# A change to a kernel

A Trainium2 kernel in raw Bass. Each change is traced through the code before it is run; then its result is given, and at the end why.

## The inputs

From the reference program:

~~~python
D_MODEL = 1024
BATCH = 1
SEQ = 256
DEPTH = 2
N_MIXERS = 2
N_A_LAYERS = (DEPTH + 1) // 2
N_B_LAYERS = DEPTH // 2
GLA_HEADS = 4
GLA_DK = (D_MODEL // 2) // GLA_HEADS
GLA_DV = D_MODEL // GLA_HEADS
GLA_GATE_RANK = 16
GLA_GATE_NORM = 16.0
GLA_CHUNK = 64
GLA_QK = GLA_HEADS * GLA_DK
GLA_V = GLA_HEADS * GLA_DV
GLA_IN = 2 * GLA_QK + 2 * GLA_V + 2 * GLA_GATE_RANK
DIFF_HEADS = 8
DIFF_DH = D_MODEL // DIFF_HEADS // 2
DIFF_QK = DIFF_HEADS * 2 * DIFF_DH
DIFF_V = DIFF_HEADS * 2 * DIFF_DH
DIFF_IN = 2 * DIFF_QK + DIFF_V
Q_BLOCK = 128
REL_BUCKETS = 32
REL_MAX_DIST = 128
D_FF = 2816
EPS = 1e-6
DEPTH_2 = 1
CTX_LEN = 256
GRID_W = 64
ATT_HEADS = 8
ATT_KV_HEADS = 2
ATT_GROUP = ATT_HEADS // ATT_KV_HEADS
ATT_HEAD_DIM = 64
WINDOW = 128
ATT_BLOCK = 128
ROPE_BASE = 10000.0
ROPE_AXIS_DIM = ATT_HEAD_DIM // 2
ML_HEADS = 4
ML_V_DIM = 128
ML_QK_DIM = 64
ML_CHUNK = 64
ML_CONV = 3
ATT_WIDTH = ATT_HEADS * ATT_HEAD_DIM
ATT_KV_WIDTH = ATT_KV_HEADS * ATT_HEAD_DIM
def setup_inputs(seed=0):
    out = dict(first_inputs(seed))
    for name, value in second_inputs(seed + 1).items():
        if name != "x":
            out[name + "_2"] = value
    return out
def setup_inputs(seed=0):
    import zlib
    import numpy as np
    out = dict(_drawn_inputs(seed))
    spreads = {}
    factors = {'gla_o_norm_g': 4.17,
     'diff_qk_norm_g': 4.176,
     'diff_subln_g': 6.499,
     'g_pre_mix_2': 5.955,
     'attn_sink_2': 8.0,
     'g_mlstm_out_2': 36.857,
     'g_post_mix_2': 18.347,
     'g_pre_ffn_2': 10.892,
     'g_post_ffn_2': 19.326}
    for name, (base, spread) in spreads.items():
        noise = np.random.default_rng([zlib.crc32(name.encode()), seed]).standard_normal(out[name].shape)
        drawn = base * np.exp(spread * noise) if base else spread * noise
        out[name] = __import__('jax').numpy.asarray(drawn.astype(out[name].dtype))
    for name, factor in factors.items():
        out[name] = (out[name] * factor).astype(out[name].dtype)
    return out
~~~

## The kernel

This version passes the check below. Parts that the changes do not touch are left out, as marked.

~~~python
from contextlib import ExitStack
import numpy as np
import concourse.bass as bass
from concourse import mybir
F32 = mybir.dt.float32
F32R = mybir.dt.float32r
U8 = mybir.dt.uint8
ALU = mybir.AluOpType
ACT = mybir.ActivationFunctionType
AX = mybir.AxisListType
P = 128
S = 256
D = 1024
KT = D // P
TT = S // P
FF = 2816
EPS = 1e-6
UC = 256
# ... lines 19 to 21 left out
GH, GDK, GDV, GRANK = 4, 128, 256, 16
# ... lines 23 to 25 left out
AH, AKV, AHD, ATG = 8, 2, 64, 4
# ... lines 27 to 42 left out
def build_blocks(nc, A, C, out, stages=ALL_STAGES, scratch=None):
# ... lines 44 to 53 left out
    with ctx:
# ... lines 55 to 57 left out
        def sem(name):
            if name not in sems:
                sems[name] = ctx.enter_context(nc.semaphore(name))
            return sems[name]
# ... lines 62 to 65 left out
        h_hi, h_lo = h_both[:, :, 0, :], h_both[:, :, 1, :]
# ... lines 67 to 71 left out
        ident = sb("ident", [P, P])
# ... lines 73 to 100 left out
        acc = ctx.enter_context(nc.psum_tensor("acc", [P, TT, D], F32))
        banks = ctx.enter_context(nc.psum_tensor("banks", [P, 4, 512], F32))
        bank = [banks[:, n, :] for n in range(4)]
# ... lines 104 to 111 left out
        def load_rows_of_pairs(sp, u, rows):
            slot = u % RING
            sp.wait_ge(sem("unit_split"), u - RING + 1)
# ... lines 115 to 117 left out
        def load_unit(sp, u, source):
            slot = u % RING
            if u >= RING:
                sp.wait_ge(sem("unit_split"), u - RING + 1)
# ... lines 122 to 124 left out
        def split_hi(eng, u):
            slot = u % RING
            eng.wait_ge(sem(f"unit_landed{slot}"), landed(u))
            if u >= RING:
                eng.wait_ge(sem("unit_used"), u - RING + 1)
            eng.activation(w_hi[:, slot, :], w_raw[:, slot, :], ACT.Copy).then_inc(sem("unit_hi"), 1)
        def split_lo(eng, u):
            slot = u % RING
            eng.wait_ge(sem("unit_hi"), u + 1)
            eng.tensor_tensor(w_lo[:, slot, :], w_raw[:, slot, :], w_hi[:, slot, :].bitcast(F32),
                              ALU.subtract).then_inc(sem("unit_split"), 1)
# ... lines 136 to 142 left out
        def transposed_columns(pe, u, outs, tok, n_tok, h_wait=None, col0=0):
            pe.wait_ge(sem("unit_split"), u + 1)
            hi, lo = as_columns(w_hi, u), as_columns(w_lo, u)
            for ct, o in enumerate(outs):
                c = slice(col0 + ct * P, col0 + (ct + 1) * P)
                for k in range(KT):
                    if h_wait is not None and ct == 0:
                        pe.wait_ge(sem("h_ready"), h_wait + k + 1)
# ... lines 151 to 154 left out
        def natural_columns(pe, u, outs, tok, h_wait=None, n_cols=UC):
            pe.wait_ge(sem("unit_split"), u + 1)
            hi, lo = as_columns(w_hi, u), as_columns(w_lo, u)
            for t, o in enumerate(outs):
                r = slice(tok + t * P, tok + (t + 1) * P)
                for k in range(KT):
                    if h_wait is not None and k % 2 == 0:
                        pe.wait_ge(sem("h_ready"), h_wait + t * KT + k + 2)
# ... lines 163 to 165 left out
        def row_quarter(pe, u, left, t, half, first, last):
            hi, lo = as_rows(w_hi, u), as_rows(w_lo, u)
            c, r = slice(half * 512, half * 512 + 512), slice(t * P, (t + 1) * P)
            for k in range(2):
                a = left(k)
                for n, (x, w) in enumerate(((a[0], hi), (a[0], lo), (a[1], hi))):
                    mm = pe.matmul(acc[:, t, c], x[:, r], w[:, k, c], start=first and k + n == 0,
                                   stop=last and k + n == 3)
            return mm
        def add_rows(pe, u, left, first):
            pe.wait_ge(sem("unit_split"), u + 1)
            for t in range(TT):
                for half in range(2):
                    mm = row_quarter(pe, u, left, t, half, first, False)
            mm.then_inc(sem("unit_used"), 1)
        def last_rows(pe, name, left, ready):
            u = base[name] + n_stage_units(name) - 2
            following = next_stage(name)
            ready(0)
            pe.wait_ge(sem("unit_split"), u + 1)
            for half in range(2):
                row_quarter(pe, u, left(0), 0, half, False, False)
            ready(1)
            pe.wait_ge(sem("unit_split"), u + 2)
            for half in range(2):
                row_quarter(pe, u + 1, left(1), 0, half, False, True).then_inc(sem("quarter_summed"), 1)
            row_quarter(pe, u, left(0), 1, 0, False, False)
            row_quarter(pe, u, left(0), 1, 1, False, False).then_inc(sem("unit_used"), 1)
            row_quarter(pe, u + 1, left(1), 1, 0, False, True).then_inc(sem("quarter_summed"), 1)
            if following and name not in POST_STAGES:
                norm_turn(pe, following, 0)
            row_quarter(pe, u + 1, left(1), 1, 1, False, True).then_inc(sem("unit_used"), 1)
            if following and name in POST_STAGES:
                norm_turn(pe, following, 0)
                keep_warm(pe, 20)
# ... lines 201 to 207 left out
        def h_ready_before(name):
            return sum({"gla": 3 * KT, "diff": 3 * KT, "mix": 4 * KT}.get(n, 2 * KT) for n in stages[:index[name]])
# ... lines 210 to 231 left out
        def norm_low(dve, name, t, pairs):
            _, n, h0, tok, g, mod = stage_norm(name)
            c = slice(tok + t * P, tok + (t + 1) * P)
            for pair in pairs:
                dve.wait_ge(sem("h_hi_ready"), h0 + t * KT + 2 * pair + 2)
                for k in (2 * pair, 2 * pair + 1):
                    if mod is None:
                        dve.scalar_tensor_tensor(h_lo[:, k, c], norm_place(t, k), g(k), h_hi[:, k, c].bitcast(F32),
                                                 ALU.mult, ALU.subtract).then_inc(sem("h_ready"), 1)
# ... lines 241 to 243 left out
                if mod is not None:
                    ks = slice(2 * pair, 2 * pair + 2)
                    dve.wait_ge(sem("h_full_ready"), KT + 2 * KT * (mods_before(n) - 1) + t * KT + 2 * pair + 2)
                    dve.tensor_tensor(h_lo[:, ks, c], h_full[:, ks, t * P:(t + 1) * P], h_hi[:, ks, c].bitcast(F32),
                                      ALU.subtract).then_inc(sem("h_ready"), 2)
# ... lines 249 to 263 left out
        def norm_high(eng, name, t, pairs):
            _, _, _, tok, g, mod = stage_norm(name)
            for pair in pairs:
                eng.wait_ge(sem("norm_turned"), norm_turned(name, t, pair))
                for k in (2 * pair, 2 * pair + 1):
                    out_ = h_hi[:, k, tok + t * P:tok + (t + 1) * P]
                    if mod is None:
                        eng.activation(out_, norm_place(t, k), ACT.Copy, scale=g(k)).then_inc(sem("h_hi_ready"), 1)
                    else:
                        eng.activation(out_, norm_place(t, k), ACT.Identity, bias=mod[:, 1, k:k + 1],
                                       scale=mod[:, 0, k:k + 1]).then_inc(sem("h_hi_ready"), 1)
# ... lines 275 to 290 left out
        def norm_turn(pe, name, t):
            h0 = stage_norm(name)[2]
            for k in range(KT):
                if k % 4 == 0:
                    pe.wait_ge(sem("norm_scaled"), 4 * stage_norm(name)[1] + 2 * t + k // 4 + 1)
                if t and k in (4, 6):
                    pe.wait_ge(sem("h_ready"), h0 + k + 2)
                pe.transpose(norm_place(t, k), xn[:, t, k * P:(k + 1) * P], ident[:, :]).then_inc(sem("norm_turned"), 1)
# ... lines 299 to 349 left out
        def ffn_scalar(eng, name):
# ... lines 351 to 353 left out
            for i in range(NI):
                if i == 0:
                    split_hi(eng, ffn_unit(name, 1, "gate"))
                eng.wait_ge(sem("unit_used"), ffn_unit(name, i, "gate") + 1)
                if i + steps > 0:
                    eng.wait_ge(sem("act_ready"), i + steps)
                eng.activation(silu_tiles, summands(GATE)[1], ACT.Copy).then_inc(sem("gate_low"), 1)
# ... lines 361 to 364 left out
                if i < NI - 1:
                    eng.wait_ge(sem("unit_used"), ffn_unit(name, i, "up") + 1)
                    if i + steps > 0:
                        eng.wait_ge(sem("act_lo_ready"), i + steps)
                    eng.activation(act_tiles, summands(UP)[1], ACT.Copy).then_inc(sem("up_low"), 1)
                    split_hi(eng, ffn_unit(name, i + 1, "up"))
                eng.wait_ge(sem("act_ready"), i + steps + 1)
                if i >= 1 and not act_apart(name, i):
                    eng.wait_ge(sem("unit_used"), ffn_unit(name, i - 1, "down") + 1)
                eng.activation(act_pair(name, i)[0], act_tiles, ACT.Copy).then_inc(sem("act_hi_ready"), 1)
# ... lines 375 to 385 left out
        def ffn_vector(eng, name):
# ... lines 387 to 389 left out
            for i in range(NI):
# ... lines 391 to 405 left out
                else:
                    eng.wait_ge(sem("unit_used"), ffn_unit(name, i, "up") + 1)
# ... lines 408 to 413 left out
                hi, lo = act_pair(name, i)
                eng.tensor_tensor(lo, act_tiles, hi.bitcast(F32), ALU.subtract).then_inc(sem("act_lo_ready"), 1)
# ... lines 416 to 437 left out
        def residual(eng, name, t, half, scale):
            if (t, half) == (TT - 1, 1):
                eng.wait_ge(sem("unit_used"), base[name] + n_stage_units(name))
# ... lines 441 to 445 left out
        def ffn_tensor(pe, name):
            steps = index_ffn[name] * NI
            h0 = h_ready_before(name)
            def first_columns():
# ... lines 450 to 452 left out
                def high(side, t, k):
                    w, c = as_columns(w_hi, units[side]), slice(t * P, (t + 1) * P)
                    for ct, o in enumerate(outs(side)):
                        pe.matmul(o[:, :, c], w[:, k, ct * P:(ct + 1) * P], h_both[:, k, :, S + t * P:S + (t + 1) * P],
                                  start=t + k == 0, stop=False)
# ... lines 458 to 460 left out
                for k in range(ahead):
                    if k % 2 == 0:
                        pe.wait_ge(sem("h_ready"), h0 + k + 2)
# ... lines 464 to 474 left out
                for k in range(KT):
                    if k % 2 == 0:
                        pe.wait_ge(sem("h_ready"), h0 + KT + k + 2)
                    for side in range(2):
                        high(side, 1, k)
                for side, u in enumerate(units):
                    pe.wait_ge(sem("unit_split"), u + 1)
# ... lines 482 to 486 left out
                    last.then_inc(sem("unit_used"), 1)
            def hidden_columns(u, at):
                hi, lo = as_columns(w_hi, u), as_columns(w_lo, u)
                t = slice(S, 2 * S)
                outs = [banks[:, at + ct, :].rearrange("p (a b) -> p a b", a=2) for ct in range(2)]
                def high(ct, k):
                    return pe.matmul(outs[ct], hi[:, k, ct * P:(ct + 1) * P], h_both[:, k, :, t], start=k == 0,
                                     stop=k == KT - 1)
# ... lines 495 to 498 left out
                pe.wait_ge(sem("unit_split"), u + 1)
# ... lines 500 to 505 left out
            def hidden_tiles(i):
                hi, lo = act_pair(name, i)
# ... lines 508 to 513 left out
            for i in range(1, NI):
                pe.wait_ge(sem("gate_summed"), steps + i)
                hidden_columns(ffn_unit(name, i, "gate"), GATE).then_inc(sem("unit_used"), 1)
# ... lines 517 to 519 left out
                if i < NI - 1:
                    hidden_columns(ffn_unit(name, i, "up"), UP).then_inc(sem("unit_used"), 1)
# ... lines 522 to 525 left out
                else:
                    transposed_columns(pe, ffn_unit(name, i, "up"), [bank[UP][:, 0:S], bank[UP + 1][:, 0:S]], S, S)\
                        .then_inc(sem("unit_used"), 1)
# ... lines 529 to 531 left out
            def ready(n):
                pe.wait_ge(sem("act_lo_ready"), steps + NI - 1 + n)
                if n == 0 and with_ada and name in ADA_STAGES[1:]:
                    pe.wait_ge(sem("gate_summed"), steps + NI)
                    ada_fold_tensor(pe, ADA_STAGES.index(name))
# ... lines 537 to 543 left out
        N_GLA_IN = 13
        GLA_COPIES = ("gate0_0", "gate0_1", "lr", "q0", "q1", "k0", "k1", "value0_0", "value0_1", "value1_0", "value1_1",
                      "gate1_0", "gate1_1")
        def gla_has(what):
            return GLA_COPIES.index(what) + 1
# ... lines 549 to 552 left out
        gla_queries_back, gla_queries = (region(QUERIES_AT + n * GH * S, GH * S) for n in range(2))
        gla_keys, gla_keys_back = (region(KEYS_AT + n * GH * S, GH * S) for n in range(2))
        gla_keys_joined = region(9216, GH * S)
        gla_abs = region(6144, 2, GH * S)
        gla_q = region(8192, GH, S)
        gla_k = region(KEYS_AT, GH, S)
# ... lines 559 to 561 left out
        gla_s = region(14336, 2, 2, GH * P)
# ... lines 563 to 565 left out
        gla_o = region(2048, TT, D)
        gla_junk = region(6144, TT, D)
        def gla_totals(d, level):
            n = GH * S >> level
            return region(TOTALS_AT + 2 * GH * S * d + 2 * (GH * S - n), n)
        def gla_halves(at, m, h, t):
            start = arena[:, at + h * S + t * P:at + h * S + (t + 1) * P]
            return bass.AP(start.tensor, start.offset, [[arena_cols, P], [2 * m, P // (2 * m)], [m + GH * S, 2], [1, m]])
        def gla_sync(sp, name):
# ... lines 575 to 587 left out
            for n in range(4):
                load_unit(sp, u + N_GLA_IN + n, wo[:, n])
# ... lines 590 to 596 left out
        def gla_scalar(eng, name):
            u = base[name]
            def used(n):
                eng.wait_ge(sem("unit_used"), gla_unit_done(n))
# ... lines 601 to 605 left out
            def gate_tile(pair, t):
                pair_done(pair, t)
                dst = gla_g1[:, t, :] if pair else gla_gates[t][:, :]
                eng.activation(dst, pair_bank(pair)[t], ACT.Silu).then_inc(sem("gla_copied"), 1)
            def value_tile(pair, t):
                pair_done(pair, t)
                c = slice((pair - 1) * 2 * UC, pair * 2 * UC)
                eng.activation(gla_v[:, t, c], pair_bank(pair)[t], ACT.Copy).then_inc(sem("gla_copied"), 1)
            def copied(n):
                used(n)
                b = bank[3 - (n - GLA_LR) % 2]
                if n == GLA_LR:
                    eng.activation(gla_lr[0:32, :], b[96:128, 0:S], ACT.Copy).then_inc(sem("gla_copied"), 1)
# ... lines 619 to 623 left out
                if not queries:
                    eng.activation(gla_keys_back[:, c], b[:, :], ACT.Copy)
                eng.activation(dst[:, c], b[:, :], ACT.Copy, scale=(GDK ** -0.5 if queries else 1.0))\
                    .then_inc(sem("gla_copied"), 1)
            def joined(level):
                eng.wait_ge(sem("gla_keys_doubled"), level)
                m = 1 << level
                for b, weighted in ((0, gla_keys), (1, gla_keys_back)):
                    c = slice(b * m, (b + 1) * m)
                    last = eng.activation(gla_blocks(gla_keys_joined, m)[:, :, c], gla_blocks(weighted, m)[:, :, c], ACT.Copy)
                last.then_inc(sem("gla_joined"), 1)
            split_hi(eng, u + 2)
            gate_tile(0, 0)
            split_hi(eng, u + 3)
            gate_tile(0, 1)
            split_hi(eng, u + 4)
            copied(GLA_LR)
            split_hi(eng, u + 5)
# ... lines 642 to 648 left out
            split_hi(eng, u + 6)
            for d in range(2):
                eng.wait_ge(sem("gla_abs"), 4 * d + 4)
                eng.activation(gla_abs[:, d, :], gla_abs[:, d, :], ACT.Exp, scale=-1.0).then_inc(sem("gla_exp"), 1)
# ... lines 653 to 656 left out
            split_hi(eng, u + 7)
            for d in range(2):
                eng.wait_ge(sem("gla_log_decay"), d + 1)
                eng.activation(gla_totals(d, 0), gla_la[:, d, :], ACT.Exp, scale=1.0 / GNORM)\
                    .then_inc(sem("gla_decay"), 1)
            copied(GLA_K)
            split_hi(eng, u + 8)
            copied(GLA_K + 1)
            split_hi(eng, u + 9)
            joined(1)
            split_hi(eng, u + 10)
# ... lines 668 to 670 left out
            split_hi(eng, u + 11)
            value_tile(1, 1)
            joined(4)
            split_hi(eng, u + 12)
            joined(5)
            value_tile(2, 0)
            joined(6)
            split_hi(eng, u + 13)
            value_tile(2, 1)
            split_hi(eng, u + 14)
            gate_tile(3, 0)
            for t in range(TT):
                for h in range(GH):
                    if h % 2 == 0:
                        eng.wait_ge(sem("gla_out"), 2 * t + h // 2 + 1)
                    n = GH * t + h
# ... lines 687 to 704 stand in the diff
                m = 1 << level
                eng.wait_ge(sem("gla_scores"), level + 1)
                eng.wait_ge(sem("gla_totals"), 2 * level)
                def half(weighted, d, b):
                    totals = gla_totals(d, level).rearrange("p (n b) -> p n b", b=2)
                    part = gla_blocks(weighted, m)[:, :, b * m:(b + 1) * m]
                    other = totals[:, :, 1 - b:2 - b].broadcast_to([P, GH * S // (2 * m), m])
                    return eng.tensor_tensor(part, part, other, ALU.mult)
                half(gla_keys, 0, 0)
                half(gla_keys_back, 1, 1).then_inc(sem("gla_keys_doubled"), 1)
                half(gla_queries, 0, 1)
                half(gla_queries_back, 1, 0).then_inc(sem("gla_weighted"), 1)
            def kept(level):
                if level < GLEVELS - 1:
                    eng.wait_ge(sem("gla_scores"), level + 1)
                    for t in range(TT):
                        eng.wait_ge(sem("gla_kept"), 2 * level + t + 1)
                        eng.copy_predicated(gla_s[:, t, t, :].rearrange("p (h i) -> p h i", h=GH),
                                            level_mask[:, level:level + 1, :].broadcast_to([P, GH, P]),
                                            acc_bank[2 * (level % 2) + t].rearrange("p (h i) -> p h i", h=GH))\
# ... lines 725 to 740 left out
            for d in range(2):
                eng.wait_ge(sem("gla_softplus"), d + 1)
                eng.wait_ge(sem("gla_min"), 4 * d + 4)
                eng.tensor_tensor(gla_la[:, d, :], gla_la[:, d, :], gla_abs[:, d, :], ALU.subtract)\
                    .then_inc(sem("gla_log_decay"), 1)
            split_lo(eng, u + 7)
            eng.wait_ge(sem("gla_copied"), gla_has("q1"))
# ... lines 748 to 752 left out
            split_lo(eng, u + 8)
            split_lo(eng, u + 9)
            eng.wait_ge(sem("masks_ready"), 1)
            eng.wait_ge(sem("gla_own"), 1)
            for t in range(TT):
                eng.tensor_copy(gla_s[:, t, t, :], bank[t][:, :]).then_inc(sem("gla_kept"), 1)
            for level in range(GLEVELS):
                if level < GLEVELS - 1:
                    doubled(level)
                kept(level)
                if level in (1, 2):
                    split_lo(eng, u + 9 + level)
# ... lines 765 to 787 stand in the diff
        def gla_pool(pool, name):
            for level in range(GLEVELS - 2):
                for d in range(2):
                    if level == 0:
                        pool.wait_ge(sem("gla_decay"), d + 1)
                    else:
                        pool.wait_ge(sem("gla_totals"), 2 * (level - 1) + d + 1)
                    totals = gla_totals(d, level).rearrange("p (n b) -> p n b", b=2)
                    pool.tensor_tensor(gla_totals(d, level + 1).unsqueeze(2), totals[:, :, 0:1], totals[:, :, 1:2],
                                       ALU.mult).then_inc(sem("gla_totals"), 1)
            for t in range(TT):
                c = slice(GH * t, GH * (t + 1))
                pool.wait_ge(sem("gla_squares"), GH * (t + 1))
                pool.tensor_scalar(mean_sq[:, c], ssq[:, c], 1.0 / GDV, EPS, ALU.mult, ALU.add)\
                    .then_inc(sem("mean_ready"), 1)
                mean_wait(pool)
                pool.tensor_tensor(rstd[:, c], mean_sq[:, c], minus_half[:, c], ALU.pow).then_inc(sem("gla_rstd"), 1)
# ... lines 805 to 819 stand in the diff
                eng.wait_ge(sem("mixer_transposed"), 4 * mixers_before(name) + b + 1)
                scale = scale_of(b) if scale_of else 1.0
                eng.activation(h_hi[:, 2 * b:2 * b + 2, S:2 * S], bank[b][:, :].rearrange("p (k t) -> p k t", k=2),
                               ACT.Copy, scale=scale).then_inc(sem("h_hi_ready"), 2)
        def mixer_split_vector(eng, name, scale_of=None, pairs=range(4)):
            h0 = h_ready_before(name) + 2 * KT
            for b in pairs:
                eng.wait_ge(sem("h_hi_ready"), h0 + 2 * b + 2)
                scale = scale_of(b) if scale_of else 1.0
                eng.scalar_tensor_tensor(h_lo[:, 2 * b:2 * b + 2, S:2 * S],
# ... lines 830 to 843 stand in the diff
            def pair_product(n, k, t, h, low):
                w = (w_lo if low else w_hi)[:, (u + n) % RING, :].rearrange("p (k c) -> p k c", k=4)
                pair, deep = (0, n) if n < GLA_LR else (1 + (n - GLA_PAIRS) // 2, (n - GLA_PAIRS) % 2)
                kk = 4 * deep + k
                last = kk == KT - 1 and (low if pair == 0 and t == 0 else h is h_lo)
                return pe.matmul(pair_bank(pair)[t], h[:, kk, S + t * P:S + (t + 1) * P], w[:, k, :],
                                 start=kk == 0 and h is h_hi and not low, stop=last)
            def half_unit(n, t):
                pe.wait_ge(sem("unit_split"), u + n + 1)
                for k in range(4):
                    pair_product(n, k, t, h_hi, False)
                    pair_product(n, k, t, h_hi, True)
                    last = pair_product(n, k, t, h_lo, False)
                return last
            def first_pair():
                def arrived(t, pair):
                    pe.wait_ge(sem("h_ready"), h0 + t * KT + 2 * pair + 2)
                pe.wait_ge(sem("unit_split"), u + 1)
                for k in range(4):
                    if k % 2 == 0:
                        arrived(0, k // 2)
                    pair_product(0, k, 0, h_hi, False)
                    pair_product(0, k, 0, h_hi, True)
                    pair_product(0, k, 0, h_lo, False)
                pe.wait_ge(sem("unit_hi"), u + 2)
                for k in range(4):
# ... lines 870 to 873 left out
                    for h in (h_hi, h_lo):
                        pair_product(1, k, 0, h, False)
                pe.wait_ge(sem("unit_split"), u + 2)
                for k in range(4):
                    last = pair_product(1, k, 0, h_hi, True)
                last.then_inc(sem("gla_tile_done"), 1)
                for deep in range(2):
                    for k in range(4):
                        if k % 2 == 0:
                            arrived(1, 2 * deep + k // 2)
                        pair_product(deep, k, 1, h_hi, False)
                        pair_product(deep, k, 1, h_hi, True)
                        last = pair_product(deep, k, 1, h_lo, False)
                    last.then_inc(sem("unit_used"), 1)
            def unit(n):
                b = bank[3 - (n - GLA_LR) % 2]
                if n >= GLA_LR + 2:
                    pe.wait_ge(sem("gla_copied"), gla_has(("lr", "q0", "q1")[n - GLA_LR - 2]))
# ... lines 892 to 895 left out
                last.then_inc(sem("unit_used"), 1)
            def fill(n, t):
                pair, deep = 1 + (n - GLA_PAIRS) // 2, (n - GLA_PAIRS) % 2
                if not deep:
                    if pair == 2:
                        pe.wait_ge(sem("gla_kept"), t + 1)
                    else:
                        pe.wait_ge(sem("gla_copied"), gla_has(f"k{t}" if pair == 1 else f"value0_{t}"))
                last = half_unit(n, t)
                if deep and t == 0:
                    last.then_inc(sem("gla_tile_done"), 1)
                elif t:
                    last.then_inc(sem("unit_used"), 1)
            def scores(level):
# ... lines 910 to 915 left out
                for i in range(TT):
                    for h in range(GH):
# ... lines 918 to 934 left out
            pe.wait_ge(sem("gla_copied"), gla_has("lr"))
# ... lines 936 to 944 left out
            fill(7, 0)
            pe.wait_ge(sem("gla_copied"), gla_has("k1"))
            for t in range(TT):
                for h in range(GH):
# ... lines 949 to 953 left out
            behind = (((7, 1),), ((8, 0),), ((8, 1), (9, 0)), ((9, 1),), ((10, 0),), ((10, 1), (11, 0)), ((11, 1),),
                      ((12, 0),))
            for level in range(GLEVELS):
                scores(level)
                for n, t in behind[level]:
                    fill(n, t)
            for i in range(TT):
                pe.wait_ge(sem("gla_kept"), 2 * GLEVELS + 1 + i)
                for h in range(GH):
                    if i == 0:
                        pe.wait_ge(sem("gla_copied"), gla_has("value0_1" if h < GH // 2 else "value1_1"))
                    for j in range(TT):
                        last = pe.matmul(acc[:, i, h * GDV:(h + 1) * GDV], gla_s[:, j, i, h * P:(h + 1) * P],
# ... lines 967 to 983 stand in the diff
        diff_qkv = region(2048, N_DIFF_IN, TT, UC)
        diff_p = region(2048, 2, 2 * S)
        diff_pt = region(3072, 2, 2 * S)
        diff_o = region(4096, TT, D)
        diff_sq = region(16896, 2, TT * UC)
        diff_q = region(8192, DH, S)
        diff_k = region(10240, DH, S)
        diff_bias = region(12288, DH, TT, S)
        diff_lv = region(16384, 4, DDH)
        diff_dot = region(16640, 2)
        diff_neg_lam = region(16642, 1)
        diff_qg = region(16643, 1)
# ... lines 996 to 1011 left out
        def diff_scalar(eng, name):
            u = base[name]
            split_hi(eng, u + 2)
            def unit(j):
                eng.wait_ge(sem("unit_used"), u + j + 1)
                eng.activation(diff_qkv[:, j, :, :].rearrange("p t c -> p (t c)"), unit_bank(j), ACT.Copy)\
# ... lines 1018 to 1024 left out
                if j < 11:
                    split_hi(eng, u + j + 3)
                if 2 <= j < 6:
# ... lines 1028 to 1030 left out
                    eng.activation(diff_q[:, 2 * n:2 * n + 2, :].rearrange("p h t -> p (h t)"), acc_bank[n], ACT.Copy,
                                   scale=diff_qg[:, :]).then_inc(sem("diff_q_ready"), 1)
            def exps(h):
                for n in range(4):
# ... lines 1035 to 1037 left out
                    eng.activation(e, e, ACT.Exp, bias=diff_max[:, h, n:n + 1], scale=-1.0, accum_out=diff_sum[:, h, n:n + 1])\
# ... lines 1039 to 1050 left out
            for h in range(DH):
# ... lines 1052 to 1058 left out
                eng.activation(diff_pt[:, h % 2, :], bank[h % 2][:, :], ACT.Copy).then_inc(sem("diff_pt_ready"), 1)
# ... lines 1060 to 1064 left out
            high = lambda *pairs: mixer_split_scalar(eng, name, lambda b: diff_og[:, :], pairs)
            high(0, 1)
            squares(DH - 1)
            split_hi(eng, u + N_DIFF_IN + 2)
            split_hi(eng, u + N_DIFF_IN + 3)
            high(2, 3)
# ... lines 1071 to 1074 left out
        def diff_vector(eng, name):
# ... lines 1076 to 1108 left out
            def logits(h):
# ... lines 1110 to 1112 left out
                for n in range(4):
                    c, t = n // 2, n % 2
                    eng.tensor_tensor_reduce(out=diff_e[:, h % 2, c, t * S:(t + 1) * S],
                                             in0=acc_bank[2 * (h % 2) + c][:, t * S:(t + 1) * S],
                                             in1=diff_bias[:, h, t, :], scale=1.0, scalar=3.0e38, op0=ALU.add,
                                             op1=ALU.min, accum_out=diff_max[:, h, n:n + 1])\
                        .then_inc(sem("diff_maxed"), 1)
            def combine(h):
# ... lines 1121 to 1123 left out
                if h == 0:
                    eng.wait_ge(sem("diff_exp_dots"), 1)
                    eng.scalar_tensor_tensor(diff_neg_lam[:, :], diff_dot[:, 1:2], LAM_INIT, diff_dot[:, 0:1],
                                             ALU.subtract, ALU.subtract).then_inc(sem("diff_lam"), 1)
# ... lines 1128 to 1144 left out
            def normed(b):
                eng.wait_ge(sem("diff_o_rstd"), b + 1)
                for t in range(TT):
                    g = diff_o[:, t, 2 * b * P:(2 * b + 2) * P].rearrange("p (g d) -> p g d", d=P)
                    r = rstd[:, 4 * b + 2 * t:4 * b + 2 * t + 2]
                    ins = eng.tensor_tensor(g, g, r.unsqueeze(2).broadcast_to([P, 2, P]), ALU.mult)
                ins.then_inc(sem("diff_normed"), 1)
# ... lines 1152 to 1174 left out
        def diff_loads(pool, before):
            steps = index_ffn[before] * NI
            pool.wait_ge(sem("strips_stored"), 16)
            for t in range(TT):
                for p in range(0, P, STRIP_COPIES):
                    pool.wait_ge(sem("act_ready"), steps + 2 + t * 4 + p // (2 * STRIP_COPIES))
                    src = bass.AP(scratch.tensor, S - 1 - t * P - p,
                                  [[2 * S - 1, STRIP_COPIES], [P * 2 * S, DH], [1, S]])
                    pool.dma_start(diff_bias[p:p + STRIP_COPIES, :, t, :], src).then_inc(sem("bias_loaded"), 16)
# ... lines 1184 to 1202 left out
        def diff_tensor(pe, name):
            u = base[name]
            h0 = h_ready_before(name)
            def unit(j):
# ... lines 1207 to 1209 left out
                natural_columns(pe, u + j, [b[:, 0:UC], b[:, UC:2 * UC]], S).then_inc(sem("unit_used"), 1)
            def first_unit(t):
                pe.wait_ge(sem("unit_split"), u + 1)
                return natural_columns(pe, u, [unit_bank(0)[:, t * UC:(t + 1) * UC]], S + t * P, h0 + t * KT)
            def second_unit_high_first():
                hi, lo, o = as_columns(w_hi, u + 1), as_columns(w_lo, u + 1), unit_bank(1)[:, 0:UC]
# ... lines 1216 to 1219 left out
                pe.wait_ge(sem("unit_split"), u + 2)
                for k in range(KT):
                    pe.matmul(o, h_hi[:, k, S:S + P], lo[:, k, :], start=False, stop=k == KT - 1)
            def turned(n):
                pe.wait_ge(sem("diff_scaled"), n + 1)
                if n >= 4:
                    pe.wait_ge(sem("diff_q_ready"), n - 3)
                for hh in range(2):
                    for t in range(TT):
                        c = hh * S + t * P
                        last = pe.transpose(acc_bank[n % 4][:, c:c + P], diff_qkv[:, n, t, hh * P:(hh + 1) * P],
                                            ident[:, :])
                last.then_inc(sem("diff_transposed"), 1)
# ... lines 1233 to 1244 left out
            def last_unit_part(part):
                j = N_DIFF_IN - 1
                hi, lo, o = as_columns(w_hi, u + j), as_columns(w_lo, u + j), unit_bank(j)
                if part == 0:
                    pe.wait_ge(sem("unit_split"), u + j + 1)
# ... lines 1250 to 1256 left out
                if part == 5:
                    last.then_inc(sem("unit_used"), 1)
# ... lines 1259 to 1289 left out
            first_unit(1).then_inc(sem("unit_used"), 1)
            natural_columns(pe, u + 1, [unit_bank(1)[:, UC:2 * UC]], S + P).then_inc(sem("unit_used"), 1)
# ... lines 1292 to 1299 left out
            def out_turned(b):
                pe.wait_ge(sem("diff_normed"), b + 1)
                pe.wait_ge(sem("diff_o_copied"), DH - 1 + b // 2)
                for k in range(2):
                    for t in range(TT):
                        kk = 2 * b + k
                        last = pe.transpose(bank[b][:, k * S + t * P:k * S + (t + 1) * P],
                                            diff_o[:, t, kk * P:(kk + 1) * P], ident[:, :])
                last.then_inc(sem("mixer_transposed"), 1)
            def tiles(n):
                return lambda k: (h_hi[:, 2 * n + k, S:2 * S], h_lo[:, 2 * n + k, S:2 * S])
            def ready(n):
                pe.wait_ge(sem("h_ready"), h0 + 2 * KT + 2 * n + 2)
# ... lines 1313 to 1496 left out
        def mix_sync(sp, name):
# ... lines 1498 to 1501 left out
            heads = A["w_out_2"][0, 0:AH * AHD].rearrange("(g n k d) c -> d g n k c", g=AKV, n=2, d=AHD)
# ... lines 1503 to 1507 left out
        def mix_loads(pool, before):
# ... lines 1509 to 1525 left out
            for dst, src in loads:
                pool.dma_start(dst, src).then_inc(sem("mix_loaded"), 16)
# ... lines 1528 to 1538 left out
        def ctx_half_tensor(pe, half):
            n = norms_before("mix")
            pe.wait_ge(sem("norm_scaled"), 4 * n + 4)
            if half:
                pe.wait_ge(sem("h_ready"), h_ready_before("mix") + 4)
# ... lines 1544 to 1548 left out
        def ctx_half_scalar(eng, half):
            m, h0 = mods_before(norms_before("mix")), h_ready_before("mix")
            for k in range(4 * half, 4 * half + 4):
                eng.wait_ge(sem("h_full_ready"), m * KT + k + 1)
                eng.activation(h_hi[:, k, 0:S], h_full[:, k, :], ACT.Copy).then_inc(sem("h_hi_ready"), 1)
        def ctx_half_vector(eng, half):
            n, h0, mod = norms_before("mix"), h_ready_before("mix"), ada_col[:, 1]
            def low(k):
                eng.wait_ge(sem("h_hi_ready"), h0 + k + 1)
                eng.tensor_tensor(h_lo[:, k, 0:S], h_full[:, k, :], h_hi[:, k, 0:S].bitcast(F32), ALU.subtract)\
                    .then_inc(sem("h_ready"), 1)
# ... lines 1560 to 1601 left out
        def mix_scalar(eng, name):
            u = base[name]
            split_hi(eng, u + 2)
            def after(n):
                split_hi(eng, u + n + 3)
                eng.wait_ge(sem("unit_used"), u + n + 1)
            def keep(what, dst, src):
                eng.activation(dst, src, ACT.Copy).then_inc(sem("mix_copied"), 1)
# ... lines 1610 to 1638 left out
            eng.activation(att_kt[:, :], acc_bank[2], ACT.Copy).then_inc(sem("att_k_ready"), 1)
# ... lines 1640 to 1650 left out
            def values(pair):
                if pair % 2:
                    eng.wait_ge(sem("unit_used"), u + MIX_MV + pair // 2 + 1)
                else:
                    eng.wait_ge(sem("ml_pair"), pair // 2 + 1)
                tiles, c = 2 * (pair % 2), (pair // 2) * UC
# ... lines 1657 to 1676 left out
            for h in range(AH):
# ... lines 1678 to 1680 left out
                eng.activation(att_pt[:, h % 2, 0, :], bank[0][:, :], ACT.Copy).then_inc(sem("att_pt0_ready"), 1)
# ... lines 1682 to 1685 left out
                if h == 2:
                    for to, source in ((ml_blocks[:, 0:3 * P], bands[:, 3 * P:6 * P]), (ml_ident, ident[:, :])):
                        eng.activation(to, source, ACT.Copy).then_inc(sem("ml_masks"), 1)
# ... lines 1689 to 1703 left out
            def turned(h):
                eng.wait_ge(sem("ml_c_transposed"), h + 1)
                for t in range(TT):
                    eng.activation(ml_pt[:, t, :], bank[t][:, :], ACT.Copy).then_inc(sem("ml_pt_ready"), 1)
# ... lines 1708 to 1720 left out
            def heads_high(pair):
                eng.wait_ge(sem("mixer_transposed"), 4 * mixers_before(name) + 1 + pair)
                for hh in range(2):
                    k = 4 + 2 * pair + hh
                    eng.activation(h_hi[:, k, 0:S], bank[3][:, hh * S:(hh + 1) * S], ACT.Copy, scale=mix_gain(k))\
                        .then_inc(sem("h_hi_ready"), 1)
            weights(0, 1)
            for b in range(2):
                eng.wait_ge(sem("att_out"), 4 * b + 4)
                eng.activation(h_hi[:, 2 * b:2 * b + 2, 0:S], halves_of(mix_out[:, b, 0:2 * S]), ACT.Copy)\
                    .then_inc(sem("h_hi_ready"), 2)
# ... lines 1732 to 1759 left out
        def post_quarter(eng, name, t, half):
            if (t, half) == (TT - 1, 1):
                eng.wait_ge(sem("unit_used"), post_units(name))
# ... lines 1763 to 1796 left out
        def mix_vector(eng, name):
# ... lines 1798 to 1812 left out
            eng.tensor_tensor(ml_g[0][g8, :], ml_i[g8, :], ml_ff[g8, :], ALU.subtract).then_inc(sem("ml_g_ready"), 1)
            g64 = slice(64, 72)
            eng.wait_ge(sem("ml_sums_ready"), 2)
            eng.tensor_tensor(ml_g[1][g64, :], ml_i[g8, :], ml_f[g8, :], ALU.subtract).then_inc(sem("ml_g_ready"), 1)
# ... lines 1817 to 1823 left out
            turned = backward[:, latent][:, ::-1]
# ... lines 1825 to 1841 left out
            def convolve(n, o, src):
                for tap in range(3):
# ... lines 1844 to 1848 left out
                    else:
                        eng.scalar_tensor_tensor(o, src(tap), w, o, ALU.mult, ALU.add).then_inc(sem("ml_convolved"), 1)
# ... lines 1851 to 1855 left out
            def logits(h):
                for t in range(TT):
# ... lines 1858 to 1861 left out
                    eng.tensor_tensor_reduce(out=halves_of(att_e[:, h % 2, t, :]),
                                             in0=halves_of(acc_bank[2 * (h % 2) + t]), in1=att_mask[t],
                                             scale=AHD ** -0.5, scalar=-3.0e38, op0=ALU.add, op1=ALU.max,
# ... lines 1865 to 1929 left out
            def heads_low(pair):
                eng.wait_ge(sem("h_hi_ready"), h_out + 4 + 2 * pair + 2)
                for hh in range(2):
                    k = 4 + 2 * pair + hh
                    eng.scalar_tensor_tensor(h_lo[:, k, 0:S], bank[3][:, hh * S:(hh + 1) * S], mix_gain(k),
                                             h_hi[:, k, 0:S].bitcast(F32), ALU.mult, ALU.subtract)\
                        .then_inc(sem("h_ready"), 1)
# ... lines 1937 to 1967 left out
            for b in range(2):
                eng.wait_ge(sem("h_hi_ready"), h_out + 2 * b + 2)
                eng.tensor_tensor(h_lo[:, 2 * b:2 * b + 2, 0:S], halves_of(mix_out[:, b, 0:2 * S]),
                                  h_hi[:, 2 * b:2 * b + 2, 0:S].bitcast(F32), ALU.subtract).then_inc(sem("h_ready"), 2)
# ... lines 1972 to 1989 left out
        def mix_tensor(pe, name):
            u, h0 = base[name], h_ready_before(name)
# ... lines 1992 to 1994 left out
            pe.wait_ge(sem("h_ready"), h0 + KT)
            natural_columns(pe, u + MIX_KV, two(bank[0]), 0).then_inc(sem("mix_kv_ctx"), 1)
            norm_turn(pe, name, 1)
            natural_columns(pe, u + MIX_KV, two(bank[1]), S, h_wait=h0 + KT).then_inc(sem("unit_used"), 1)
            transposed_columns(pe, u + MIX_GATES, [acc_bank[2]], 0, 2 * S).then_inc(sem("unit_used"), 1)
            natural_columns(pe, u + MIX_Q, two(acc_bank[3]), S).then_inc(sem("unit_used"), 1)
# ... lines 2001 to 2004 left out
            natural_columns(pe, u + MIX_Q + 1, two(bank[0]), S).then_inc(sem("unit_used"), 1)
            transposed_columns(pe, u + MIX_MK, [bank[1][:, :], bank[2][:, :]], 0, 2 * S).then_inc(sem("unit_used"), 1)
            transposed_columns(pe, u + MIX_MQ, two(acc_bank[1]), S, S).then_inc(sem("unit_used"), 1)
# ... lines 2008 to 2012 left out
            for j, dst in enumerate((acc_bank[3], bank[0])):
                for b in range(2):
                    for t in range(TT):
                        src = att_q[:, t, (2 * j + b) * P:(2 * j + b + 1) * P]
# ... lines 2017 to 2034 left out
                    last.then_inc(sem("unit_used"), 1)
# ... lines 2036 to 2102 left out
                natural_columns(pe, u + MIX_MO + 1, two(bank[3]), S).then_inc(sem("unit_used"), 1)
            def first_gate_part(part):
                v = u + MIX_MO
                hi, lo = as_columns(w_hi, v), as_columns(w_lo, v)
                if part == 0:
                    pe.wait_ge(sem("mix_copied"), copied("mv3"))
                    pe.wait_ge(sem("unit_split"), v + 1)
# ... lines 2110 to 2117 left out
                    last.then_inc(sem("unit_used"), 1)
# ... lines 2119 to 2121 left out
                    pe.wait_ge(sem("h_ready"), h_out + 6)
# ... lines 2123 to 2129 left out
                last.then_inc(sem("mixer_transposed"), 1)
            def tiles(n):
                return lambda k: (h_hi[:, 2 * n + k, 0:S], h_lo[:, 2 * n + k, 0:S])
            def ready(n):
                pe.wait_ge(sem("h_ready"), h_out + 2 * n + 2)
# ... lines 2135 to 2223 left out
            sp.dma_start(ident[:, :], C["ident"]).then_inc(sem("ident_loaded"), 16)
# ... lines 2225 to 2313 left out
        def stage_norm(name):
            n, h0 = norms_before(name), h_ready_before(name)
            if name == "mix":
                n, h0 = n + 1, h0 + KT
# ... lines 2318 to 2426 left out
        def _(sp):
# ... lines 2428 to 2441 left out
        def _(eng):
# ... lines 2443 to 2446 left out
        def _(eng):
# ... lines 2448 to 2451 left out
        def _(pool):
# ... lines 2453 to 2455 left out
        def _(pe):
# ... lines 2457 to 2474 left out
    half, exact = 16, 8
# ... lines 2476 to 2482 left out
    both = np.concatenate([np.zeros((S, S)), window], 1).astype(np.float32)
# ... lines 2484 to 2509 left out
def kernel(**inputs):
# ... lines 2511 to 2514 left out
    for name in INPUTS:
        a = np.ascontiguousarray(inputs[name])
        arrays[f"in_{name}"] = a
        A[name] = nc.dram_tensor(f"in_{name}", a.shape, mybir.dt.from_np(a.dtype), kind="ExternalInput").ap()
# ... lines 2519 to 2521 left out
    scratch = nc.dram_tensor("strips", (DH, P, 2 * S), F32, kind="Internal").ap()
# ... lines 2523 to 2526 left out
~~~

## The check

Each version is built for the chip and then run in the instruction-level simulator with its race detector on. The run must end, and the outputs must be finite and agree with the reference within bounds. A version can fail by a data race, a semaphore race, a deadlock, NaN or inf, wrong values, a read of memory that it has not written, or a refusal by the build. The simulator fills memory that was never written with NaN and refuses most reads of bytes that still belong to an earlier tile. The race detector takes semaphore waits and drains, with what follows from them, as order. Queue order serves between TensorE's matmuls and transposes, except in the row-tile case below; on another engine it does not order a compute instruction's write after an earlier compute instruction's read, whatever the distance. It also counts as data races, when nothing orders them, two engines on one PSUM bank and 32-partition quadrant, reads included; two matmuls from different row tiles of one tiling mode into one bank and quadrant; and two Pool instructions in which different Q7 cores both read or both write the same 16 partitions, the cores being counted from each operand's start partition. A wait on an engine's compute instruction covers its earlier compute instructions. Most reads of SBUF or PSUM bytes last written under another tensor's name are refused, padding included.

## Change 1, to the kernel above

~~~diff
--- before.py
+++ after.py
@@ -687,18 +687,25 @@
                     eng.activation(gla_junk[:, t, h * S:(h + 1) * S], acc[:, t, h * GDV:(h + 1) * GDV], ACT.Square,
                                    accum_out=ssq[:, n:n + 1])\
                         .then_inc(sem("gla_squares"), 1)
+            def high(t):
+                for half in range(2):
+                    eng.wait_ge(sem("mixer_transposed"), 4 * mixers_before(name) + 2 * t + half + 1)
+                    for odd in range(2):
+                        src, hi, _ = gla_turned(t, half, odd)
+                        eng.activation(hi, src, ACT.Copy, scale=gla_gain(odd)).then_inc(sem("h_hi_ready"), 1)
+            high(0)
             gate_tile(3, 1)
-            for k in range(KT):
-                if k % 2 == 0:
-                    eng.wait_ge(sem("mixer_transposed"), 4 * mixers_before(name) + k // 2 + 1)
-                eng.activation(h_hi[:, k, S:2 * S], bank[k // 2][:, (k % 2) * S:(k % 2 + 1) * S], ACT.Copy,
-                               scale=gla_gain(k)).then_inc(sem("h_hi_ready"), 1)
-                if k == 3:
-                    split_hi(eng, u + 15)
+            split_hi(eng, u + 15)
+            high(1)
             split_hi(eng, u + 16)
             border_scalar(eng, name)
         def gla_gain(k):
             return cols[:, COL_GLAG + k % 2:COL_GLAG + k % 2 + 1]
+        def gla_turned(t, half, odd):
+            k = 4 * half + odd
+            src = bank[2 * t + half][:, :].rearrange("p (k c) -> p k c", k=4)[:, odd:4:2]
+            c = slice(S + t * P, S + (t + 1) * P)
+            return src, h_hi[:, k:4 * half + 4:2, c], h_lo[:, k:4 * half + 4:2, c]
         def gla_vector(eng, name):
             u = base[name]
             def doubled(level):
@@ -765,23 +772,29 @@
                 elif level in (4, 5):
                     split_lo(eng, u + 8 + level)
             split_lo(eng, u + 14)
-            for t in range(TT):
+            h0 = h_ready_before(name) + 2 * KT
+            def normed(t, heads):
                 eng.wait_ge(sem("gla_rstd"), t + 1)
-                eng.wait_ge(sem("gla_copied"), gla_has(f"gate1_{t}"))
-                for h in range(GH):
+                for h in heads:
+                    if h == GH // 2:
+                        eng.wait_ge(sem("gla_copied"), gla_has(f"gate1_{t}"))
                     c = slice(h * GDV, (h + 1) * GDV)
                     n = t * GH + h
                     half = slice((h % 2) * GDV, (h % 2 + 1) * GDV)
                     gate = gla_gates[t][:, half] if h < 2 else gla_g1[:, t, half]
                     eng.scalar_tensor_tensor(gla_o[:, t, c], acc[:, t, c], rstd[:, n:n + 1], gate,
                                              ALU.mult, ALU.mult).then_inc(sem("gla_normed"), 1)
-            h0 = h_ready_before(name) + 2 * KT
-            for k in range(KT):
-                if k % 2 == 0:
-                    eng.wait_ge(sem("h_hi_ready"), h0 + k + 2)
-                eng.scalar_tensor_tensor(h_lo[:, k, S:2 * S], bank[k // 2][:, (k % 2) * S:(k % 2 + 1) * S], gla_gain(k),
-                                         h_hi[:, k, S:2 * S].bitcast(F32), ALU.mult, ALU.subtract)\
-                    .then_inc(sem("h_ready"), 1)
+            def low(t):
+                for half in range(2):
+                    for odd in range(2):
+                        eng.wait_ge(sem("h_hi_ready"), h0 + 4 * t + 2 * half + odd + 1)
+                        src, hi, lo = gla_turned(t, half, odd)
+                        eng.scalar_tensor_tensor(lo, src, gla_gain(odd), hi.bitcast(F32), ALU.mult, ALU.subtract)\
+                            .then_inc(sem("h_ready"), 1)
+            normed(0, range(GH))
+            low(0)
+            normed(1, range(GH))
+            low(1)
             split_lo(eng, u + 15)
             split_lo(eng, u + 16)
             border_vector(eng, name, 1.0)
@@ -805,15 +818,6 @@
             border_pool(pool, name)
         def mixers_before(name):
             return sum(n in ("gla", "diff", "mix") for n in stages[:index[name]])
-        def mixer_transpose(pe, name, src, ready):
-            ready()
-            for b in range(4):
-                for k in range(2):
-                    for t in range(TT):
-                        kk = 2 * b + k
-                        last = pe.transpose(bank[b][:, k * S + t * P:k * S + (t + 1) * P],
-                                            src[:, t, kk * P:(kk + 1) * P], ident[:, :])
-                last.then_inc(sem("mixer_transposed"), 1)
         def mixer_split_scalar(eng, name, scale_of=None, pairs=range(4)):
             h0 = h_ready_before(name) + 2 * KT
             for b in pairs:
@@ -830,14 +834,6 @@
                                          bank[b][:, :].rearrange("p (k t) -> p k t", k=2), scale,
                                          h_hi[:, 2 * b:2 * b + 2, S:2 * S].bitcast(F32), ALU.mult,
                                          ALU.subtract).then_inc(sem("h_ready"), 2)
-        def mixer_project(pe, name, u):
-            h0 = h_ready_before(name) + 2 * KT
-            def tiles(n):
-                return lambda k: (h_hi[:, 2 * n + k, S:2 * S], h_lo[:, 2 * n + k, S:2 * S])
-            for n in range(2):
-                pe.wait_ge(sem("h_ready"), h0 + 2 * n + 2)
-                add_rows(pe, u + n, tiles(n), n == 0)
-            last_rows(pe, name, lambda n: tiles(2 + n), lambda n: pe.wait_ge(sem("h_ready"), h0 + 2 * (2 + n) + 2))
         def gla_tensor(pe, name):
             u = base[name]
             h0 = h_ready_before(name)
@@ -967,17 +963,42 @@
                                          gla_v[:, j, h * GDV:(h + 1) * GDV], start=j == 0, stop=j == 1)
                     if h % 2:
                         last.then_inc(sem("gla_out"), 1)
-            fill(12, 1)
-            for t in range(TT):
+            def last_gate(ks):
+                for k in ks:
+                    pair_product(12, k, 1, h_hi, False)
+                    pair_product(12, k, 1, h_hi, True)
+                    last = pair_product(12, k, 1, h_lo, False)
+                return last
+            def turned(t):
                 pe.wait_ge(sem("gla_normed"), GH * (t + 1))
-                for k in range(KT):
-                    if (t, k) == (0, 6):
-                        pe.wait_ge(sem("gla_copied"), gla_has("gate1_1"))
-                    last = pe.transpose(bank[k // 2][:, (k % 2) * S + t * P:(k % 2) * S + (t + 1) * P],
-                                        gla_o[:, t, k * P:(k + 1) * P], ident[:, :])
-                    if t == TT - 1 and k % 2:
-                        last.then_inc(sem("mixer_transposed"), 1)
-            mixer_project(pe, name, u + N_GLA_IN)
+                for half in range(2):
+                    for k in range(4):
+                        kk = 4 * half + k
+                        last = pe.transpose(bank[2 * t + half][:, k * P:(k + 1) * P], gla_o[:, t, kk * P:(kk + 1) * P],
+                                            ident[:, :])
+                    last.then_inc(sem("mixer_transposed"), 1)
+            def tiles(n):
+                return lambda k: (h_hi[:, 2 * n + k, S:2 * S], h_lo[:, 2 * n + k, S:2 * S])
+            def ready(n, t):
+                pe.wait_ge(sem("h_ready"), h0 + 2 * KT + 4 * t + 2 * (n // 2) + 2)
+            def project_rows(n, t):
+                ready(n, t)
+                pe.wait_ge(sem("unit_split"), u + N_GLA_IN + n + 1)
+                for half in range(2):
+                    mm = row_quarter(pe, u + N_GLA_IN + n, tiles(n), t, half, n == 0, False)
+                if t == TT - 1:
+                    mm.then_inc(sem("unit_used"), 1)
+            pe.wait_ge(sem("unit_split"), u + 13)
+            last_gate(range(1))
+            turned(0)
+            last_gate(range(1, 4)).then_inc(sem("unit_used"), 1)
+            project_rows(0, 0)
+            pe.wait_ge(sem("gla_copied"), gla_has("gate1_1"))
+            turned(1)
+            project_rows(1, 0)
+            project_rows(0, 1)
+            project_rows(1, 1)
+            last_rows(pe, name, lambda n: tiles(2 + n), lambda n: ready(2 + n, 1))
         N_DIFF_IN = 12
         STRIP_COPIES = 16
         diff_e = region(0, 2, 2, 2 * S)
~~~

### Trace

1. The diff in order.
   - gla_scalar: the loop over `k` becomes `high(0)`, `gate_tile(3, 1)`, `split_hi(u + 15)`, `high(1)`. `high` waits on `mixer_transposed`, reads `bank[2*t+half]`, writes `h_hi` and increments `h_hi_ready`.
   - New `gla_turned`: a view of one bank as four 128-column blocks, taking the even or the odd ones.
   - gla_vector: `normed(t, heads)` and `low(t)` alternate by token tile. The gate wait moves to `h == GH // 2`, and `low` waits on `h_hi_ready`.
   - `mixer_transpose` and `mixer_project` go.
   - gla_tensor: `fill(12, 1)` is cut into `last_gate` parts around `turned(0)`. Then come `turned(1)`, `project_rows` and `last_rows`, on banks 0 to 3, `acc`, `unit_used`, `mixer_transposed` and `h_ready`.

2. Indices. `turned(t)` puts block kk = 4*half + k in `bank[2t+half]`, columns k*128. `gla_turned(t, half, odd)` takes blocks odd and odd+2, and `h_hi[:, 4*half+odd : 4*half+4 : 2, c]` gives kk = 4*half+odd and two more. For t=0, half=1, odd=1 these are kk 5 and 7, columns S..S+127, from bank 1. The gain depends on k % 2, which is odd. Source and destination are both [P, 2, 128]; fp32 PSUM reads are legal on ScalarE and VectorE. The mapping holds.

3. Counts. `mixer_transposed` gains one per half: 2 per t and 4 in all, as before; `high` waits for 2t+half+1, giving 1, 2, 3, 4. `h_hi_ready` gains 4 per t and 8 in all, matching the old KT. `h_ready` gains one per `low` instruction, 8 in all. `ready(n, t)` asks for 4t + 2(n//2) + 2: n=0, t=0 gives 2 (half 0, kk 0..3, covering units n=0 and 1); `ready(2, 1)` gives 8. Right.

4. Does cutting `fill(12, 1)` lose anything? Units 7, 8 are pair 1, 9, 10 pair 2 and 11, 12 pair 3, so unit 12 has deep = 1. There `fill` made no bank wait, only `half_unit`'s `unit_split` u+13, which is now written out. The group open in bank 3 (kk 4..7) is interrupted by transposes into banks 0 and 1. By the Trainium skill's PSUM page a first write clears bits only in its own bank, so bank 3's sum survives. `unit_used` is still incremented after k = 3.

5. Bank reuse on PE. `turned(0)` writes banks 0 and 1, which held pair 2 (`fill` for it waits on `gla_kept` t+1, set by the copy from `bank[t]`). The value loop already waited for `value1_1`, copied out of those banks. `turned(1)` writes banks 2 and 3 after `gate1_1`, the thirteenth copy, covering the twelfth too. Closed.

6. `normed` with the later gate wait. h = 0 and 1 read `gla_gates[t]`, copied before `q1`, which the vector engine has already waited for. h = 2 waits for `gate1_t`. `gla_rstd` t+1 follows four squares per tile, so the sums in `acc[:, t]` exist. `project_rows(0, 0)` overwrites `acc[:, 0]` behind `gla_normed` 4, and `project_rows(0, 1)` overwrites `acc[:, 1]` behind 8. Both readers of `acc` are covered.

7. Could the engines wait in a ring? `high(0)` needs `turned(0)`, which needs `normed(0)`, which needs `gate1_0`, copied earlier. `gate_tile(3, 1)` needs unit 12, finished after `turned(0)`. `split_hi(u + 15)` needs `unit_used` u+16-RING, and RING's line is left out. With RING = 2 the passing code would already stall: `split_hi(u + 10)` would need unit 8, used in `behind[2]` after level 2's scores, while later `joined` calls stand behind that split. So RING is taken as at least 3, and u+13 is enough, incremented by `last_gate` before `turned(1)`. `split_hi(u + 16)` needs at most u+14, from `project_rows(0, 1)`, which hangs on `low(1)` and not on that split. No ring found.

8. Now the two readers of a transposed bank. Scalar, t=0, half=0: after `mixer_transposed` 1 it issues odd=0, `eng.activation(hi, src, ...)`, reading bank 0 blocks 0 and 2, then odd=1, reading bank 0 blocks 1 and 3. Each increments `h_hi_ready` by 1, and no wait lies between them. Vector, `low(0)`, half=0, odd=0: `eng.wait_ge(sem("h_hi_ready"), h0 + 4 * t + 2 * half + odd + 1)`, that is h0+1. Then `scalar_tensor_tensor` reads `src`, bank 0 blocks 0 and 2.

9. Is the scalar's odd=1 read of bank 0 finished when the vector's odd=0 read begins? The value h0+1 is met by the first activation alone; the second raises the count to h0+2. Nothing on the scalar side waits for the vector between the two. So activation odd=1 and vector odd=0 both read bank 0 on all 128 partitions with no order between them. Their columns differ, but the Trainium skill's PSUM page says two engines collide by bank and quadrant, reads against reads and disjoint columns included.

10. Does any other edge order that pair? The removed code waited `h0 + k + 2` at even k, after both activations of a bank, so one engine had left the bank before the other began. The new wait drops that margin. The vector's odd=1 instruction waits for h0+2, which is too late for odd=0. The pair repeats for half=1 (bank 1, h0+3) and t=1 (bank 2 at h0+5, bank 3 at h0+7). No printed edge closes it.

11. The removed helpers have no remaining caller in the printed lines; `diff_tensor` has its own `out_turned`, `tiles` and `ready`. The callers in left-out lines cannot be checked.

12. Weighing: indices, counts, bank reuse by PE and the waiting order all hold. The unordered pair in step 9 exists on every schedule, since a semaphore value of h0+1 never covers the second activation. The forecast is a PSUM bank conflict between ScalarE and VectorE on bank 0, met at the first `low(0)` instruction and reported as a data race.

Verdict before the run: it fails with a data race (chance of passing: 4 in 100).

### Result

The version failed with a data race.

~~~text
PsumBankConflict: PSUM bank conflict (core 0): DVE READ(banks) and the earlier Activation READ(banks) both use PSUM bank 4, partitions 0-31, and nothing orders them: the earlier instruction is Activation instruction #189 and engine DVE is only synchronized with Activation instructions through #188.
Prior Instruction I-954 : ACT Activation out=[dt.float32r@h_both_set+1280:[[8192, 128], [2048, 2], [1, 128]]] in=[dt.float32@banks_set+128:[[2048, 128], [256, 2], [1, 128]], 0, dt.float32@cols_set+124:[[125, 128], [1, 1]], 0] func=ActivationFunctionType.Copy  update:S[h_hi_ready]++1
Current Instruction I-2940 : DVE TensorScalarPtr wait:S[h_hi_ready]>=33 out=[dt.float32r@h_both_set+768:[[8192, 128], [2048, 2], [1, 128]]] in=[dt.float32@banks_set:[[2048, 128], [256, 2], [1, 128]], dt.float32@cols_set+123:[[125, 128], [1, 1]], dt.float32@h_both_set+256:[[8192, 128], [2048, 2], [1, 128]]] op0=AluOpType.mult reverse0=False op1=AluOpType.subtract reverse1=False apply_transpose=False is_tensor_scalar_addr=False is_scalar_tensor_tensor=True is_tensor_tensor_scan=False negate_second_output=False  update:S[h_ready]++1
~~~

## Trying a fix

Step 9 found it. I-954 is `high(0)` with odd = 1, reading `banks_set+128`; I-2940 is `low(0)` with odd = 0, reading `banks_set`. Its wait of 33 is h0 + 1, with h0 = 32, so it reaches only Activation #188, not #189. Each half needs both activations counted.

~~~diff
--- before.py
+++ after.py
@@ -788,5 +788,5 @@
                 for half in range(2):
                     for odd in range(2):
-                        eng.wait_ge(sem("h_hi_ready"), h0 + 4 * t + 2 * half + odd + 1)
+                        eng.wait_ge(sem("h_hi_ready"), h0 + 4 * t + 2 * half + 2)
                         src, hi, lo = gla_turned(t, half, odd)
                         eng.scalar_tensor_tensor(lo, src, gla_gain(odd), hi.bitcast(F32), ALU.mult, ALU.subtract)\
~~~

The waits become h0 + 2, 4, 6 and 8, so both activations of a bank finish before the vector engine reads it, while the scalar engine may go on to the next bank. Neither activation of a half waits for `low`, so no ring appears and no count changes. `turned(1)` and the open sum in bank 3 use other banks than `low(0)`. What remains is a second fault in left-out lines, such as an arena overlap or the value of `RING`. Chance of passing: 88 in 100.

The patched version passed the check.

The pass confirms that waits of h0 + 2, 4, 6 and 8 order each scalar read of a bank before the vector's reads there; the patched version was not run on a chip. The patch cures the fault and keeps the split by token tile. It gives up the overlap of `low` at `odd` = 0 with the second activation on that bank. The forecast's "open sum in bank 3" rests on left-out `pair_bank`.

## Why change 1 failed

The rule comes from the message and from the Trainium skill's PSUM page: two engines on one bank and quadrant conflict, reads against reads and disjoint columns included. The removed code waited `h0 + k + 2` at even k, after both activations on a bank.

A chip would likely be harmed too: by that page overlapping reads of this kind raise `PSUM_COLLISION` and mostly return wrong data (not run for this kernel).

The trace in hindsight. The forecast was right, and by the real cause. Steps 8 and 9 decided it, and both hold. Steps 2 and 3 recount correctly (kk 5 and 7 in bank 1; four, eight and eight increments), and so do the further pairs of step 10 at h0 + 3, h0 + 5 and h0 + 7. Step 7 inferred `RING`, and steps 4 and 5 placed pairs in banks, with `RING`, `scores` and `pair_bank` left out. The patched version keeps those lines, so its pass settles the waiting order and bank reuse for the check.

To carry over. When a change splits the reading of one PSUM bank into several instructions on one engine and lets a second engine follow by a per-instruction count, check that each of its accesses is ordered, before or after, against every one of those reads in the same bank and 32-partition quadrant, even where the columns differ. The same holds where either access is a write.
